# A change to a kernel

A Trainium2 kernel in raw Bass. Each change is traced through the code before it is run; then its result is given, and at the end why.

## The inputs

From the reference program:

~~~python
D_MODEL = 2048
BATCH = 1
SEQ = 256
DEPTH = 1
DEC_BATCH = 8
DEC_SEQ = 8
PAST_LEN = 2048
PAGE_SIZE = 128
N_HEADS_ATTN = 8
HEAD_DIM_QK = 64
HEAD_DIM_V = 2 * HEAD_DIM_QK
ATTN_WIDTH = N_HEADS_ATTN * HEAD_DIM_V
CONV_WIDTH = D_MODEL - ATTN_WIDTH
CONV_GROUPS = 8
CONV_KERNEL = 31
D_FF = 5632
D_PLE = 256
Q_BLOCK = 128
RMS_EPS = 1e-6
LN_EPS = 1e-5
NEG_INF = -1e30
QK_COLS = N_HEADS_ATTN * 2 * HEAD_DIM_QK
IN_COLS = 2 * QK_COLS + ATTN_WIDTH + 2 * CONV_WIDTH
POOL_NUM, POOL_DEN = 5, 4
kernel_name = "hymba_diffattn_conformer_step"
~~~

The reference program's inputs, by name, type and shape:

~~~text
x_prompt: float32 [1, 256, 2048]
x_sample: float32 [8, 8, 2048]
cache_k: float32 [1, 160, 128, 8, 128]
cache_v: float32 [1, 160, 128, 8, 128]
state_conv: float32 [1, 8, 30, 1024]
page_table: int32 [8, 16]
p_prompt: float32 [1, 1, 256, 256]
p_sample: float32 [1, 8, 8, 256]
g_ffn1: float32 [1, 2048]
w_ffn1_gate: float32 [1, 2048, 5632]
w_ffn1_up: float32 [1, 2048, 5632]
w_ffn1_down: float32 [1, 5632, 2048]
g_mix: float32 [1, 2048]
w_in: float32 [1, 2048, 5120]
lambda_q1: float32 [1, 64]
lambda_k1: float32 [1, 64]
lambda_q2: float32 [1, 64]
lambda_k2: float32 [1, 64]
g_subln: float32 [1, 128]
w_dw: float32 [1, 31, 1024]
b_dw: float32 [1, 1024]
g_conv_norm: float32 [1, 1024]
b_conv_norm: float32 [1, 1024]
w_out: float32 [1, 2048, 2048]
g_ffn2: float32 [1, 2048]
w_ffn2_gate: float32 [1, 2048, 5632]
w_ffn2_up: float32 [1, 2048, 5632]
w_ffn2_down: float32 [1, 5632, 2048]
g_ple: float32 [1, 2048]
w_ple_gate: float32 [1, 2048, 2048]
w_ple_proj: float32 [1, 256, 2048]
g_final: float32 [2048]
~~~

## The kernel

This version passes the check below. Parts that the changes do not touch are left out, as marked.

~~~python
from contextlib import ExitStack
import numpy as np
import concourse.bass as bass
from concourse import mybir
F32 = mybir.dt.float32
F32R = mybir.dt.float32r
I32 = mybir.dt.int32
ALU = mybir.AluOpType
ACT = mybir.ActivationFunctionType
AX = mybir.AxisListType
P = 128
D = 2048
SEQ = 256
NB = 8
TS = 8
NTOK = SEQ + NB * TS
KD = D // P
DFF = 5632
FPC = 4
CHUNKS = DFF // P // FPC
HEADS = 8
QD = 64
PAGE = 128
PAST = 2048
PAGES = PAST // PAGE
NPOOL = 160
TAPS = 31
HIST = TAPS - 1
TAP_STEPS = TAPS + 1
PLE_K = 2
RMS_EPS = 1e-6
LN_EPS = 1e-5
LAM_INIT = 0.2
MASKED = -1e32
SLAB = 16
RAW = 4
FFN_SLABS = 12
N_FFN = CHUNKS * FFN_SLABS
N_IN = 40
N_PRE = 8
N_WIN = N_IN - N_PRE
RING = 5
WBUF = 3
GROUPS = PAGES // 4
LAG = 2
FIRST_VALUES = GROUPS * LAG
QUARTERS = GROUPS * (NB + LAG)
POOL_TAPS = (27,) * 7 + (16,)
TAPPED = [sum(POOL_TAPS[:c]) for c in range(9)]
RESTED = [sum(TAPS - n + 1 for n in POOL_TAPS[:c]) for c in range(9)]
S_FFN1 = 0
S_IN = S_FFN1 + N_FFN
S_OUT = S_IN + N_PRE
S_FFN2 = S_OUT + KD
S_PLE = S_FFN2 + N_FFN
N_PLE = 2 + KD
SLABS_ALL = S_PLE + N_PLE
Y_PIECES = ((0, 2), (2, 5), (5, 9), (9, 13), (13, 16))
KV_SLOTS = PAGES // 2
N_KEYS = NB * TS
KCOLS = PAST + NB * TS
EV0 = 4
G_FFN1, G_MIX, G_FFN2, G_PLE, G_FINAL = (KD * i for i in range(5))
G_CN = KD * 5
B_CN = G_CN + 8
G_SUB = B_CN + 8
N_VEC = G_SUB + 1
CONV_AT = (10, 13, 16, 18, 21, 23, 26, 29)
MEAN_AT = tuple(t + 5 for t in CONV_AT)
TAPS_AT = tuple(tuple(range(max(CONV_AT[c] + 2, MEAN_AT[c - 1] if c else 0), MEAN_AT[c])) for c in range(8))
def tile_at(times, t):
    return times.index(t) if t in times else None
def taps_at(t):
    for c, quarters in enumerate(TAPS_AT):
        if t in quarters:
            n, i = len(quarters), quarters.index(t)
            first, end = TAPS * i // n, TAPS * (i + 1) // n
            cuts = [first + (end - first) * k // 5 for k in (0, 2, 3, 5)]
            return c, list(zip(cuts, cuts[1:])), i == n - 1
    return None
HEAD_AT = (11, 13, 16, 18, 21, 23, 26, 28)
def head_at(t):
    return HEAD_AT.index(t) if t in HEAD_AT else None
V_AT = {8: (0,), 9: (1,), 10: (2,), 11: (3,), 12: (4, 5), 13: (6,), 14: (7,)}
def slabs_at(t):
    if t < 8:
        return (t,)
    value, gate = tile_at(CONV_AT, t), tile_at(CONV_AT, t - 1)
    conv = (16 + 2 * value,) if value is not None else (17 + 2 * gate,) if gate is not None else ()
    return conv + tuple(8 + j for j in V_AT.get(t, ()))
PROC = [k for t in range(QUARTERS) for k in slabs_at(t)]
PROC_AT = {k: p for p, k in enumerate(PROC)}
assert sorted(PROC) == list(range(N_WIN))
def splits_at(t):
    return slabs_at(t)[1:] + slabs_at(t + 1)[:1] if t >= 8 else slabs_at(t + 1)[:1]
def ring_order():
    order = [("S", 0)]
    for t in range(QUARTERS):
        it, q = divmod(t, GROUPS)
        b = it - LAG
        if it < NB:
            order += [("K", KV_SLOTS * it + 2 * q + e) for e in range(2)]
        coming = splits_at(t)
        order += [("S", k) for k in coming[:1]]
        if t == QUARTERS - 2:
            order.append(("O", 0))
        if b >= 0:
            order += [("V", KV_SLOTS * b + 2 * q + e) for e in range(2)]
        order += [("S", k) for k in coming[1:]]
    return order
def score_order():
    order = [(b, q) for b in range(2) for q in range(GROUPS)] + [(b, "new") for b in range(2)]
    return order + [(b, g) for b in range(2, NB) for g in (*range(GROUPS), "new")]
SCORE_AT = {what: n for n, what in enumerate(score_order())}
ORDER = ring_order()
RING_AT = {what: n for n, what in enumerate(ORDER)}
OUT_SLOT = (1, 2, 3, 0)
assert RING_AT["O", 0] % RING == OUT_SLOT[0]
TURN_AT = {0: 0, 1: 1, "new": 2, 2: 3, 3: 4}
PARTS = 5
QBUF = 3
def hymba_step(nc, x_t, slabs_ffn1, slabs_in, slabs_out, slabs_ffn2, slabs_ple, k_pool, v_pool, pages,
               state_ext, p_t, vecs, dw, lams, y_t, k_t, v_tok, conv_p, conv_s):
    ctx = ExitStack()
    with ctx:
        arena_bytes = nc.sbuf_bytes_remaining - 64
        start = nc.sbuf_base
        arena_bytes -= arena_bytes % 64
        ctx.enter_context(nc.sbuf_tensor("arena", [P, arena_bytes // 4], F32))
        start = (start + 31) // 32 * 32
        at = [start]
        def place(name, shape, dt=F32, offset=None):
            size = int(np.prod(shape[1:])) * 4
            size = (size + 31) // 32 * 32
            if offset is None:
                offset = at[0]
                at[0] += size
            assert offset + size <= start + arena_bytes, (name, offset + size - start, arena_bytes)
            return nc.alloc_sbuf_tensor_at(name, shape, dt, offset=offset)
        h_at = at[0]
        h = place("h", [P, KD, NTOK])
        h_keep = nc.dram_tensor("h_keep", (P, KD, NTOK), F32, kind="Internal").ap()
        x_at = at[0]
        x_hi = place("x_hi", [P, KD, NTOK], F32R)
        x_lo = place("x_lo", [P, KD, NTOK], F32R)
        raw = [place(f"raw{i}", [P, SLAB * P]) for i in range(RAW)]
        w_at = at[0]
        w_hi = [place(f"w_hi{i}", [P, SLAB, P], F32R) for i in range(2)]
        w_lo = [place(f"w_lo{i}", [P, SLAB, P], F32R) for i in range(2)]
        mid_at = at[0]
        mid_hi = place("mid_hi", [P, FPC, NTOK], F32R)
        mid_lo = place("mid_lo", [P, FPC, NTOK], F32R)
        qk_at = at[0]
        qT = place("qT", [P, HEADS, NTOK])
        kT = place("kT", [P, HEADS, NTOK])
        v_at = at[0]
        vtok = place("vtok", [P, 3, HEADS * P])
        u_p = place("u_p", [P, 8, HIST + SEQ])
        u_s = place("u_s", [P, 8, NB, HIST + TS])
        oT = qT
        sig = [place(f"sig{i}", [P, NTOK]) for i in range(2)]
        tmp = [place(f"tmp{i}", [P, NTOK]) for i in range(2)]
        gated = place("gated", [P, NTOK])
        ssq = place("ssq", [P, NTOK])
        rms = ssq
        rinv = place("rinv", [P, NTOK])
        ident = place("ident", [P, P])
        ones = place("ones", [P, P])
        vec = place("vec", [P, N_VEC])
        wdw = place("wdw", [P, 8, TAPS + 1])
        eps = place("eps", [P, 2])
        slope_s = place("slope_s", [P, 1])
        odd_i = place("odd_i", [P, 1], I32)
        odd = place("odd", [P, 1])
        lam_row = place("lam_row", [1, 4, QD], offset=mid_at)
        lam_s = place("lam_s", [1, 8])
        neglam = place("neglam", [P, 1])
        g_sub8 = place("g_sub8", [P, 1])
        page_row = place("page_row", [1, NB * PAGES], I32)
        l_part = [place(f"l_part{i}", [P, 5]) for i in range(2)]
        l_sum = place("l_sum", [P, 1])
        l_inv = [place(f"l_inv{i}", [P, 1]) for i in range(2)]
        g_max = [place(f"g_max{i}", [P, 5]) for i in range(2)]
        g_top = place("g_top", [P, 5])
        neg_max = place("neg_max", [P, 1])
        e_bias = [place(f"e_bias{i}", [P, 5]) for i in range(2)]
        off_tab = place("off_tab", [P, 5])
        head_max = place("head_max", [P, 2, 2])
        head_sum = place("head_sum", [P, 2, 2])
        head_inv = place("head_inv", [P, 2, 2])
        head_c1 = place("head_c1", [P, 2])
        et_at = at[0]
        ET = [place(f"ET{i}", [P, 4, P]) for i in range(2)]
        ET_new = [place(f"ET_new{i}", [P, P]) for i in range(2)]
        wT_p = place("wT_p", [P, 3 * P])
        head_sq = place("head_sq", [P, SEQ])
        y_c = place("y_c", [P, NTOK])
        y_odd = place("y_odd", [P, SEQ])
        tap_s = [place(f"tap_s{i}", [P, NB, TS]) for i in range(2)]
        y_rest = place("y_rest", [P, NB, TS])
        y_s0 = place("y_s0", [P, NB, TS])
        x2_hi = place("x2_hi", [P, KD, NTOK], F32R, offset=qk_at)
        x2_lo = place("x2_lo", [P, KD, NTOK], F32R, offset=v_at)
        S = [place(f"S{i}", [P, KCOLS], offset=h_at + 4 * KCOLS * i) for i in range(2)]
        S_p = place("S_p", [P, 2, 3 * P], offset=h_at + 2 * KCOLS * 4)
        ring = raw + [place("raw4", [P, SLAB * P], offset=w_at + 3 * 4 * SLAB * P)]
        wh_at = [w_at + 4 * SLAB * P * i for i in (0, 2, 1)]
        wh_hi = [place(f"wh_hi{i}", [P, 8, P], F32R, offset=o) for i, o in enumerate(wh_at)]
        wh_lo = [place(f"wh_lo{i}", [P, 8, P], F32R, offset=o + 4 * 8 * P) for i, o in enumerate(wh_at)]
        def region(offset, end):
            cur = [offset]
            def put(name, shape, dt=F32):
                t = place(name, shape, dt, offset=cur[0])
                cur[0] += (int(np.prod(shape[1:])) * 4 + 31) // 32 * 32
                assert cur[0] <= end, name
                return t
            return put
# ... lines 218 to 243 left out
        bank = [ctx.enter_context(nc.psum_tensor(f"bank{i}", [P, 512], F32)) for i in range(8)]
        NORM = bank[7]
        K_BANK, T_BANK, E_BANK = bank[0], bank[2], bank[3]
        O_BANK = (bank[4], bank[1])
        D_BANK, G_BANK, H_BANK = bank[5], bank[6], bank[7]
        STATS = E_BANK[:, 2 * N_KEYS:2 * N_KEYS + NTOK]
        def sem(name):
            return ctx.enter_context(nc.semaphore(name))
# ... lines 252 to 314 left out
        comb_mm = sem("comb_mm")
        o_done = sem("o_done")
        h_scored = sem("h_scored")
        hs_done = sem("hs_done")
# ... lines 319 to 356 left out
        N_SMALL = 2
        def E(s):
            return s + 1 + EV0
        X_FFN1, X_IN, X_FFN2, X_PLE = (KD * i for i in range(4))
        X_OF = {0: X_FFN1, 1: X_IN, 2: X_FFN2, 3: X_PLE}
        GAINS = {0: G_FFN1, 1: G_MIX, 2: G_FFN2, 3: G_PLE}
        X_BUF = {0: (x_hi, x_lo), 1: (x_hi, x_lo), 2: (x2_hi, x2_lo), 3: (x_hi, x_lo)}
        OUT_ORDER = list(range(HEADS, KD)) + list(range(HEADS))
        S_PARTS = ((SEQ, NTOK - TS), (NTOK - TS, NTOK))
        XO = {"conv_a": 1, "heads_a": 2, "conv_b": 3, "sample_a": 4, "sample_b": 5}
        FIRST_USE = {HEADS + 4: "conv_b", 0: "sample_b"}
        def ring_full(what):
            n = RING_AT[what]
            return n % RING, 16 * (n // RING + 1)
        def window(b, head):
            flat = Qb[b % QBUF][:, :, :].rearrange("p h n -> p (h n)")
            at = 64 * (head // 2) + 16 * (head % 2)
            return flat[:, at:at + 32]
# ... lines 375 to 377 left out
            def slab(src, idx, s, slot, wait):
                if wait == "split":
                    sp.wait_ge(w_lo_done, s - RAW + 1)
                sp.dma_start(raw[slot][:, :], src[idx, :, :]).then_inc(raw_in[slot], 16)
# ... lines 382 to 398 left out
            def numbers(at):
                return [sp.value_load(page_row[0:1, 2 * at + e:2 * at + e + 1], min_val=0, max_val=NPOOL - 1)
                        for e in range(2)]
            def two_pages(pool, pages_, slot):
                for e, page in enumerate(pages_):
                    sp.dma_start(ring[slot][:, 1024 * e:1024 * e + 1024],
                                 pool[bass.ds(page, 1), :, :].rearrange("o p n -> (o p) n")
                                 ).then_inc(ring_in[slot][e], 16)
# ... lines 407 to 478 left out
                def add(n, u):
                    pool.wait_ge(sq_done, KD * norm + n + 1)
                    pool.wait_ge(ssq_done, KD * norm + n)
                    nc.gpsimd.tensor_tensor(ssq[:, :], ssq[:, :], tmp[u][:, :], ALU.add).then_inc(ssq_done, 1)
# ... lines 483 to 549 left out
                def spread(k):
                    return wdw[:, c, k:k + 1].unsqueeze(2).to_broadcast([P, NB, TS])
# ... lines 552 to 582 left out
        def _(act):
            def split_half(e):
                act.wait_ge(raw_in[0] if e else half_in, 16)
                src = raw[0][:, :].rearrange("p (k n) -> p k n", n=P)
                nc.scalar.copy(w_hi[0][:, 8 * e:8 * e + 8, :], src[:, 8 * e:8 * e + 8, :]
                               ).then_inc(w_hi_done if e else half_hi, 1)
            def split_next(base, i4, j):
                n = j + 1
                act.wait_ge(raw_in[n % 4], 16 * (base // 4 + i4 + n // 4 + 1))
                act.wait_ge(slab_done, base + 4 * i4 + j)
                nc.scalar.copy(w_hi[n % 2][:, :, :], raw[n % 4][:, :].rearrange("p (k n) -> p k n", n=P)
                               ).then_inc(w_hi_done, 1)
            def square(norm, n, buf):
                act.wait_ge(h_done, KD * norm + n + 1)
                if norm or n >= 2:
                    act.wait_ge(ssq_done, KD * norm + n - 1)
                nc.scalar.activation(tmp[buf][:, :], h[:, bass.ds(n, 1), :].rearrange("p o n -> p (o n)"),
                                     ACT.Square).then_inc(sq_done, 1)
            def root(norm):
                act.wait_ge(norm_mm, norm + 1)
                nc.scalar.activation(rms[:, :], NORM[:, 0:NTOK], ACT.Sqrt, bias=eps[:, 0:1],
                                     scale=1.0 / D).then_inc(rms_done, 1)
            def upper(norm, n):
                nc.scalar.activation(X_BUF[norm][0][:, bass.ds(n, 1), :].rearrange("p o n -> p (o n)"),
                                     h[:, bass.ds(n, 1), :].rearrange("p o n -> p (o n)"), ACT.Copy,
                                     scale=vec[:, bass.ds(GAINS[norm] + n, 1)]).then_inc(x_hi_done, 1)
            def squares(norm, d):
                for q in range(4):
                    square(norm, 4 * d + q, q % 2)
            def ffn_chunk(base, i, f_base, lag=None, norm_in=None, norm=None):
                s0 = base + FFN_SLABS * i
                def sigmoid(j):
                    if j < 8 and j % 2 == 0:
                        f = j // 2
                        act.wait_ge(gated_done, f_base + FPC * i + f + 1)
                        nc.scalar.activation(sig[f % 2][:, :], gated[:, :], ACT.Sigmoid).then_inc(sig_done, 1)
# ... lines 619 to 639 left out
            def ffn(base, f_base, norm, lag):
                ffn_chunk(base, 0, f_base, lag=lag, norm_in=norm - 1)
                with act.Fori(1, CHUNKS - 1) as i:
                    ffn_chunk(base, i, f_base)
                ffn_chunk(base, CHUNKS - 1, f_base, norm=norm)
# ... lines 645 to 662 left out
            def exp_tables():
                nc.scalar.preload_act_table_set("natural_log_exp_and_others")
            def sigmoid_tables():
                nc.scalar.preload_act_table_set("sigmoid_and_others")
            def half_up(n):
                slot, full = ring_full(("S", PROC[n // 2]))
                e = n % 2
                act.wait_ge(ring_in[slot][e], full)
                if n < WBUF:
                    act.wait_ge(slab_done, S_OUT - 1 if n < 2 else S_OUT)
                else:
                    act.wait_ge(half_mm, n - WBUF + 1)
                nc.scalar.copy(wh_hi[n % WBUF][:, :, :],
                               ring[slot][:, 1024 * e:1024 * e + 1024].rearrange("p (k n) -> p k n", n=P)
                               ).then_inc(wh_done, 1)
            def v_copy(j):
                act.wait_ge(v_turned, j + 1)
                nc.scalar.copy(vtok[:, :, P * j:P * j + P],
                               E_BANK[:, 0:3 * P].rearrange("p (a n) -> p a n", n=P)
                               ).then_inc(vtok_done, 1)
# ... lines 683 to 686 left out
                for g in groups:
                    cols = slice(512 * g, 512 * g + 512) if g < 4 else slice(PAST, KCOLS)
                    nc.scalar.activation(S[b % 2][:, cols], S[b % 2][:, cols], ACT.Exp,
                                         bias=e_bias[b % 2][:, g:g + 1],
                                         accum_out=l_part[b % 2][:, g:g + 1]).then_inc(exped, 1)
            def copy_ET(b, g):
                act.wait_ge(turned, PARTS * b + TURN_AT[g] + 1)
                if g == "new":
                    if b >= 2:
                        act.wait_ge(new_weighed, b - 1)
                    nc.scalar.copy(ET_new[b % 2][P - N_KEYS:P, :], T_BANK[P - N_KEYS:P, 0:P]).then_inc(et_done, 1)
                else:
                    if GROUPS * b + g >= 2:
                        act.wait_ge(v_used, KV_SLOTS * b + 2 * g - 2)
                    nc.scalar.copy(ET[g % 2][:, :, :], T_BANK[:, :].rearrange("p (a n) -> p a n", n=P)
                                   ).then_inc(et_done, 1)
            def out_read(b):
                act.wait_ge(v_used, KV_SLOTS * b + KV_SLOTS)
                act.wait_ge(new_weighed, b + 1)
                act.wait_ge(l_done, b + 1)
                if b:
                    act.wait_ge(comb_mm, b)
                nc.scalar.activation(O_n[:, :, :], O_BANK[b % 2][:, 0:2 * P].rearrange("p (s d) -> p s d", d=P),
                                     ACT.Copy, scale=l_inv[b % 2][:, :]).then_inc(o_read, 1)
            def head_exps(hd):
                act.wait_ge(h_maxed, 2 * hd + 2)
                for m in range(2):
                    nc.scalar.activation(S_p[:, m, 0:P], S_p[:, m, 0:P], ACT.Exp,
                                         bias=head_max[:, 0, m:m + 1], accum_out=head_sum[:, 0, m:m + 1])
                for m in range(2):
                    e = nc.scalar.activation(S_p[:, m, P:3 * P], S_p[:, m, P:3 * P], ACT.Exp,
                                             bias=head_max[:, 1, m:m + 1], accum_out=head_sum[:, 1, m:m + 1])
                e.then_inc(h_exped, 1)
            def head_copy(hd):
                act.wait_ge(h_turned, hd + 1)
                if hd:
                    act.wait_ge(h_pv, hd)
                nc.scalar.copy(wT_p[:, :], G_BANK[:, 0:3 * P]).then_inc(h_wT, 1)
            def head_out(hd):
                act.wait_ge(h_pv, hd + 1)
                if hd:
                    act.wait_ge(sub_done, hd)
                nc.scalar.activation(head_sq[:, :], H_BANK[:, 0:SEQ], ACT.Square).then_inc(sub_sqd, 1)
                nc.scalar.copy(oT[:, hd, 0:SEQ], H_BANK[:, 0:SEQ]).then_inc(h_o, 1)
            def head_root(hd):
                act.wait_ge(sub_mm, hd + 1)
                nc.scalar.activation(head_sq[:, :], G_BANK[:, 0:SEQ], ACT.Ln, bias=eps[:, 0:1],
                                     scale=1.0 / P).then_inc(sub_log, 1)
                act.wait_ge(sub_log, hd + 1)
                nc.scalar.activation(head_sq[:, :], head_sq[:, :], ACT.Exp, scale=-0.5).then_inc(sub_r, 1)
            def conv_square(c):
                act.wait_ge(ln_d, c + 1)
                nc.scalar.activation(sig[1][:, :], tmp[1][:, :], ACT.Square).then_inc(ln_sq, 1)
            def conv_root(c):
                act.wait_ge(var_mm, c + 1)
                if c:
                    act.wait_ge(ln_z, c)
                nc.scalar.activation(rms[:, :], STATS, ACT.Ln, bias=eps[:, 1:2],
                                     scale=1.0 / P).then_inc(ln_log, 1)
                act.wait_ge(ln_log, c + 1)
                nc.scalar.activation(rms[:, :], rms[:, :], ACT.Exp, scale=-0.5).then_inc(ln_r, 1)
            def conv_sigmoid(c):
                act.wait_ge(ln_z, c + 1)
                nc.scalar.activation(sig[1][:, :], tmp[1][:, :], ACT.Sigmoid, bias=vec[:, B_CN + c:B_CN + c + 1]
                                     ).then_inc(ln_sig, 1)
            def glu_sigmoid(c):
                act.wait_ge(conv_read, 2 * c + 2)
                if c:
                    act.wait_ge(u_done, c)
                nc.scalar.activation(sig[0][:, :], gated[:, :], ACT.Sigmoid).then_inc(glu_sig, 1)
            def sample_square(part):
                act.wait_ge(o_done, (NB - 1, NB)[part])
                c0, c1 = S_PARTS[part]
                nc.scalar.activation(s_norm[part][:, :, :], oT[:, :, c0:c1], ACT.Square).then_inc(s_sqd, 1)
            def sample_root(part, out):
                act.wait_ge(s_mm, part + 1)
                n = HEADS * (S_PARTS[part][1] - S_PARTS[part][0])
                flat = s_norm[part][:, :, :].rearrange("p h n -> p (h n)")
                nc.scalar.activation(flat, out[:, 0:n], ACT.Ln, bias=eps[:, 0:1], scale=1.0 / P).then_inc(s_log, 1)
                act.wait_ge(s_log, part + 1)
                nc.scalar.activation(flat, flat, ACT.Exp, scale=-0.5).then_inc(s_r, 1)
            def conv_upper(c0, c1, name):
                act.wait_ge(half_mm, 2 * N_WIN)
                act.wait_ge(ln_done, c1)
                nc.scalar.copy(x_hi[:, HEADS + c0:HEADS + c1, 0:SEQ], u_p[:, c0:c1, 0:SEQ])
                nc.scalar.copy(x_hi[:, HEADS + c0:HEADS + c1, SEQ:NTOK].rearrange("p k (s t) -> p k s t", t=TS),
                               u_s[:, c0:c1, :, 0:TS]).then_inc(xo_hi, 1)
            def heads_upper(h0, h1, name):
                act.wait_ge(half_mm, 2 * N_WIN)
                act.wait_ge(sub_done, h1)
                nc.scalar.copy(x_hi[:, h0:h1, 0:SEQ], oT[:, h0:h1, 0:SEQ]).then_inc(xo_hi, 1)
            def sample_upper(part, name):
                c0, c1 = S_PARTS[part]
                act.wait_ge(s_done, part + 1)
                nc.scalar.copy(x_hi[:, 0:HEADS, c0:c1], oT[:, :, c0:c1]).then_inc(xo_hi, 1)
            def slab_upper(j):
                act.wait_ge(raw_in[OUT_SLOT[j]], 16 * (S_OUT // 4 + 1))
                act.wait_ge(half_mm, 2 * N_WIN)
                if j:
                    act.wait_ge(v_used, KV_SLOTS * NB)
                nc.scalar.copy(w_hi[j][:, :, :], raw[OUT_SLOT[j]][:, :].rearrange("p (k n) -> p k n", n=P)
                               ).then_inc(w_hi_done, 1)
            exp_tables()
            half_up(0)
            half_up(1)
            for t in range(FIRST_VALUES):
                for k in splits_at(t):
                    half_up(2 * PROC_AT[k])
                    half_up(2 * PROC_AT[k] + 1)
            exp_scores(0, (0, 1, 4, 2, 3))
            for t in range(FIRST_VALUES, QUARTERS - GROUPS):
                it, q = divmod(t, GROUPS)
                b = it - LAG
                value, gate, glued = (tile_at(CONV_AT, t - n) for n in range(3))
                meant, scaled_c, swished = (tile_at(MEAN_AT, t - n) for n in range(3))
                begun_head, turned_head, ended_head = head_at(t), head_at(t - 1), head_at(t - 2)
                first = [2 * PROC_AT[k] + e for k in splits_at(t)[:1] for e in range(2)]
                second = [2 * PROC_AT[k] + e for k in splits_at(t)[1:] for e in range(2)]
                if q == 0 and b >= 2:
                    out_read(b - 1)
                if first:
                    half_up(first[0])
                copy_ET(b, q)
                if t - 1 in V_AT:
                    v_copy(V_AT[t - 1][-1])
                if t == FIRST_VALUES + 7:
                    out_read(0)
                if turned_head is not None:
                    head_exps(turned_head)
                if ended_head is not None:
                    head_out(ended_head)
                exp_scores(it - 1, ((0,), (1, 4), (2,), (3,))[q])
                if meant is not None:
                    conv_square(meant)
                if ended_head is not None:
                    head_root(ended_head)
                if first:
                    half_up(first[1])
                if q == 1:
                    copy_ET(b, "new")
                if turned_head is not None:
                    head_copy(turned_head)
                if gate is not None or scaled_c is not None:
                    sigmoid_tables()
                    if scaled_c is not None:
                        conv_sigmoid(scaled_c)
                    if gate is not None:
                        glu_sigmoid(gate)
                    exp_tables()
                if len(V_AT.get(t, ())) == 2:
                    v_copy(V_AT[t][0])
                if meant is not None:
                    conv_root(meant)
                for n in second:
                    half_up(n)
                if t == 32:
                    conv_upper(0, 4, "conv_a")
                if t == 33:
                    heads_upper(0, HEADS, "heads_a")
            b = NB - 1
            out_read(b - 1)
            copy_ET(b, 0)
            copy_ET(b, 1)
            copy_ET(b, "new")
            conv_upper(4, 8, "conv_b")
            copy_ET(b, 2)
            sample_square(0)
            slab_upper(0)
            copy_ET(b, 3)
            sample_root(0, G_BANK)
            sample_upper(0, "sample_a")
            out_read(b)
            sample_square(1)
            sample_root(1, H_BANK)
            sample_upper(1, "sample_b")
            slab_upper(1)
            def out_tile(i, j):
                n = 4 * i + j + 1
                if n in (2, 3):
                    act.wait_ge(raw_in[OUT_SLOT[n]], 16 * (S_OUT // 4 + 1))
                    act.wait_ge(slab_done, S_OUT + n - 1)
                    nc.scalar.copy(w_hi[n % 2][:, :, :], raw[OUT_SLOT[n]][:, :].rearrange("p (k n) -> p k n", n=P)
                                   ).then_inc(w_hi_done, 1)
                elif n > 3:
                    split_next(S_OUT, i, j)
                act.wait_ge(h_done, KD * 2 + 4 * i + j + 1)
                upper(2, 4 * i + j)
                square(2, 4 * i + j, j % 2)
            act.wait_ge(stored, 16 * 3)
            for n in range(KD):
                out_tile(n // 4, n % 4)
            act.wait_ge(p_in, 16)
            nc.scalar.copy(p_hi[:, :, :], p_raw[:, :, :]).then_inc(p_hi_done, 1)
            ffn(S_FFN2, 44, 3, 0)
            for j in range(2):
                split_next(S_PLE, 0, j)
                if j == 0:
                    squares(3, 3)
            def scaled(n):
                act.wait_ge(h_done, KD * 4 + n + 1)
                nc.scalar.activation(h_g[:, bass.ds(n, 1), :].rearrange("p o n -> p (o n)"),
                                     h[:, bass.ds(n, 1), :].rearrange("p o n -> p (o n)"), ACT.Copy,
                                     scale=vec[:, bass.ds(G_FINAL + n, 1)]).then_inc(hg_done, 1)
            def gates(i, first, last):
                s0 = S_PLE + 2 + 4 * i
                def gate(j):
                    act.wait_ge(evacuated, E(s0 + j))
                    nc.scalar.activation(sig[j % 2][:, :], gated[:, :], ACT.Sigmoid).then_inc(sig_done, 1)
                for j in range(4):
                    n = j + 3
                    if not (last and j == 3):
                        act.wait_ge(raw_in[n % 4], 16 * (S_PLE // 4 + i + n // 4 + 1))
                        act.wait_ge(slab_done, s0 + j)
                        nc.scalar.copy(w_hi[n % 2][:, :, :], raw[n % 4][:, :].rearrange("p (k n) -> p k n", n=P)
                                       ).then_inc(w_hi_done, 1)
                    if first and j == 1:
                        root(3)
                        gate(0)
                    elif not (first and j == 0):
                        square(4, 4 * i + j - 1, (j - 1) % 2)
                    if first and j == 1:
                        square(4, 0, 0)
                    if not (first and j == 0):
                        gate(j)
                        if not (last and j == 3):
                            scaled(4 * i + j - 1)
            gates(0, True, False)
            with act.Fori(1, 3) as i:
                gates(i, False, False)
            gates(3, False, True)
            exp_tables()
            square(4, KD - 1, 1)
            scaled(KD - 2)
            scaled(KD - 1)
            act.wait_ge(norm_mm, 5)
            nc.scalar.activation(rms[:, :], NORM[:, 0:NTOK], ACT.Ln, bias=eps[:, 0:1], scale=1.0 / D
                                 ).then_inc(rms_done, 1)
            act.wait_ge(rms_done, 5)
            nc.scalar.activation(rinv[:, :], rms[:, :], ACT.Exp, scale=-0.5).then_inc(r_done, 1)
        @block.vector
        def _(dve):
            vt = nc.vector
            def split_next(base, i4, j):
                n = j + 1
                dve.wait_ge(w_hi_done, base + 4 * i4 + j + 2)
                split(n)
            def split(n):
                vt.tensor_tensor(w_lo[n % 2][:, :, :], raw[n % 4][:, :].rearrange("p (k n) -> p k n", n=P),
                                 w_hi[n % 2][:, :, :].bitcast(F32), ALU.subtract).then_inc(w_lo_done, 1)
            def split_half(e):
                src = raw[0][:, :].rearrange("p (k n) -> p k n", n=P)
                dve.wait_ge(w_hi_done if e else half_hi, 1)
                vt.tensor_tensor(w_lo[0][:, 8 * e:8 * e + 8, :], src[:, 8 * e:8 * e + 8, :],
                                 w_hi[0][:, 8 * e:8 * e + 8, :].bitcast(F32), ALU.subtract
                                 ).then_inc(w_lo_done if e else half_lo, 1)
            def tile_of(t, n):
                return t[:, bass.ds(n, 1), :].rearrange("p o n -> p (o n)")
            def lower(norm, n):
                hi, lo = X_BUF[norm]
                dve.wait_ge(x_hi_done, X_OF[norm] + n + 1)
                vt.scalar_tensor_tensor(out=tile_of(lo, n), in0=tile_of(h, n),
                                        scalar=vec[:, bass.ds(GAINS[norm] + n, 1)],
                                        in1=tile_of(hi, n).bitcast(F32), op0=ALU.mult, op1=ALU.subtract
                                        ).then_inc(x_done, 1)
            def invert(norm):
                dve.wait_ge(rms_done, norm + 1)
                vt.reciprocal(rinv[:, :], rms[:, :]).then_inc(r_done, 1)
                dve.wait_ge(r_done, norm + 1)
# ... lines 955 to 1008 left out
            def ffn(base, f_base, norm, lag):
                ffn_chunk(base, 0, f_base, lag=lag, norm_in=norm - 1)
                with dve.Fori(1, CHUNKS - 1) as i:
                    ffn_chunk(base, i, f_base)
                ffn_chunk(base, CHUNKS - 1, f_base, norm=norm)
# ... lines 1014 to 1033 left out
            def query_tile(i, j):
                dve.wait_ge(slab_done, S_IN + 4 * i + j + 1)
                vt.scalar_tensor_tensor(out=tile_of(qT, 4 * i + j), in0=bank[j][:, 0:NTOK], scalar=QD ** -0.5,
                                        in1=rinv[:, :], op0=ALU.mult, op1=ALU.mult).then_inc(evacuated, 1)
# ... lines 1038 to 1110 left out
            def out_store(b):
                dve.wait_ge(comb_mm, b + 1)
                at = N_KEYS * (b % 2)
                vt.tensor_copy(oT[:, :, SEQ + TS * b:SEQ + TS * b + TS].rearrange("p (j s) q -> p s j q", s=2),
                               E_BANK[:, at:at + N_KEYS].rearrange("p (s j q) -> p s j q", s=2, q=TS)
                               ).then_inc(o_done, 1)
            def read_k(j):
                dve.wait_ge(half_mm, 2 * PROC_AT[j] + 2)
                vt.tensor_tensor(kT[:, j, :], (G_BANK if j % 2 else D_BANK)[:, 0:NTOK], rinv[:, :], ALU.mult
                                 ).then_inc(k_read, 1)
            def read_v(j):
                dve.wait_ge(half_mm, 2 * PROC_AT[8 + j] + 2)
                if j:
                    dve.wait_ge(v_turned, j)
                vt.tensor_tensor(v_buf[:, :], E_BANK[:, 0:NTOK], rinv[:, :], ALU.mult).then_inc(v_read, 1)
            def read_value(c):
                dve.wait_ge(half_mm, 2 * PROC_AT[16 + 2 * c] + 2)
                vt.tensor_tensor(tmp[0][:, :], D_BANK[:, 0:NTOK], rinv[:, :], ALU.mult).then_inc(conv_read, 1)
            def read_gate(c):
                dve.wait_ge(half_mm, 2 * PROC_AT[17 + 2 * c] + 2)
                vt.tensor_tensor(gated[:, :], D_BANK[:, 0:NTOK], rinv[:, :], ALU.mult).then_inc(conv_read, 1)
# ... lines 1132 to 1144 left out
                def w(k):
                    return wdw[:, c, k:k + 1]
                def u(k):
                    return u_p[:, c, k:k + SEQ]
# ... lines 1149 to 1160 left out
            def conv_center(c):
                dve.wait_ge(mean_mm, c + 1)
                if c:
                    dve.wait_ge(ln_done, c)
                vt.scalar_tensor_tensor(out=tmp[1][:, :], in0=STATS, scalar=-1.0 / P, in1=y_c[:, :],
                                        op0=ALU.mult, op1=ALU.add).then_inc(ln_d, 1)
            def conv_scale(c):
                dve.wait_ge(ln_r, c + 1)
                vt.scalar_tensor_tensor(out=tmp[1][:, :], in0=tmp[1][:, :], scalar=vec[:, G_CN + c:G_CN + c + 1],
                                        in1=rms[:, :], op0=ALU.mult, op1=ALU.mult).then_inc(ln_z, 1)
# ... lines 1171 to 1204 left out
            def head_scale(hd):
                dve.wait_ge(sub_r, hd + 1)
                dve.wait_ge(h_o, hd + 1)
                o = oT[:, hd, 0:SEQ]
                vt.scalar_tensor_tensor(out=o, in0=o, scalar=g_sub8[:, :], in1=head_sq[:, :],
                                        op0=ALU.mult, op1=ALU.mult).then_inc(sub_done, 1)
            def sample_scale(part):
                c0, c1 = S_PARTS[part]
                dve.wait_ge(s_r, part + 1)
                vt.scalar_tensor_tensor(out=oT[:, :, c0:c1], in0=oT[:, :, c0:c1], scalar=g_sub8[:, :],
                                        in1=s_norm[part][:, :, :], op0=ALU.mult, op1=ALU.mult).then_inc(s_done, 1)
# ... lines 1216 to 1234 left out
            def sample_added(c):
                dve.wait_ge(s_tapped, TAPPED[c + 1])
                dve.wait_ge(s_rest, RESTED[c + 1] - 1)
                ys = y_c[:, SEQ:NTOK].rearrange("p (s t) -> p s t", t=TS)
                vt.tensor_tensor(ys, y_s[c % 2][:, :, :], y_rest[:, :, :], ALU.add).then_inc(s_rest, 1)
            def heads_lower(h0, h1, name):
                dve.wait_ge(xo_hi, XO[name])
                vt.tensor_tensor(x_lo[:, h0:h1, 0:SEQ], oT[:, h0:h1, 0:SEQ],
                                 x_hi[:, h0:h1, 0:SEQ].bitcast(F32), ALU.subtract).then_inc(xo_lo, 1)
            def sample_lower(part, name):
                c0, c1 = S_PARTS[part]
                dve.wait_ge(xo_hi, XO[name])
                vt.tensor_tensor(x_lo[:, 0:HEADS, c0:c1], oT[:, :, c0:c1], x_hi[:, 0:HEADS, c0:c1].bitcast(F32),
                                 ALU.subtract).then_inc(xo_lo, 1)
            def slab_lower(j):
                dve.wait_ge(w_hi_done, S_OUT + j + 1)
                vt.tensor_tensor(w_lo[j][:, :, :], raw[OUT_SLOT[j]][:, :].rearrange("p (k n) -> p k n", n=P),
                                 w_hi[j][:, :, :].bitcast(F32), ALU.subtract).then_inc(w_lo_done, 1)
# ... lines 1253 to 1255 left out
            dve.wait_ge(h_kept, 16)
            for t in range(FIRST_VALUES):
                it, q = divmod(t, GROUPS)
                if t < 7:
                    read_scores(it, q)
# ... lines 1261 to 1270 left out
            dve.wait_ge(consts, 2)
            for t in range(FIRST_VALUES, QUARTERS - GROUPS):
                it, q = divmod(t, GROUPS)
                b = it - LAG
                value, gate, glued = (tile_at(CONV_AT, t - n) for n in range(3))
                meant, scaled_c, swished = (tile_at(MEAN_AT, t - n) for n in range(3))
                begun_head, turned_head, ended_head = head_at(t), head_at(t - 1), head_at(t - 2)
                first = [2 * PROC_AT[k] + e for k in splits_at(t)[:1] for e in range(2)]
                second = [2 * PROC_AT[k] + e for k in splits_at(t)[1:] for e in range(2)]
                new_scores = q == GROUPS - 1 and it < NB
                double = len(V_AT.get(t, ())) == 2
                tapped_c, ranges, ends = taps_at(t) or (None, (), False)
                if meant is not None:
                    sample_added(meant)
                if t - 1 in V_AT:
                    read_v(V_AT[t - 1][-1])
                if scaled_c is not None:
                    conv_scale(scaled_c)
# ... lines 1289 to 1316 left out
                if double:
                    read_v(V_AT[t][0])
                for n in second[:1]:
                    half_low(n)
# ... lines 1321 to 1415 left out
        def _(pe):
            mm = nc.tensor.matmul
            def three(out, w2, t, xh, xl, start, stop):
                mm(out, w_hi[w2][:, t, :], xh, start=start, stop=False)
                mm(out, w_hi[w2][:, t, :], xl, start=False, stop=False)
                return mm(out, w_lo[w2][:, t, :], xh, start=False, stop=stop)
# ... lines 1422 to 1431 left out
            def sum_features(norm):
                pe.wait_ge(ssq_done, KD * norm + KD)
                mm(NORM[:, 0:NTOK], ones[:, :], ssq[:, :], start=True, stop=True).then_inc(norm_mm, 1)
# ... lines 1435 to 1460 left out
            def ffn(base, f_base, norm, lag):
                ffn_chunk(base, 0, f_base, norm, lag)
                with pe.Fori(1, CHUNKS) as i:
                    ffn_chunk(base, i, f_base, norm, lag)
# ... lines 1465 to 1479 left out
            def pages_of(slot):
                return ring[slot][:, :].rearrange("p (g h k) -> p g h k", g=2, h=HEADS)
            def arrived(what):
                slot, full = ring_full(what)
                for e in range(2):
                    pe.wait_ge(ring_in[slot][e], full)
                return pages_of(slot)
# ... lines 1487 to 1495 left out
            def k_slab(j):
                if j >= 2:
                    pe.wait_ge(k_read, j - 1)
                for e in range(2):
                    half_of(2 * PROC_AT[j] + e, (G_BANK if j % 2 else D_BANK)[:, 0:NTOK])
            def v_half(j, e):
                if e == 0 and j:
                    pe.wait_ge(vtok_done, j)
                half_of(2 * PROC_AT[8 + j] + e, E_BANK[:, 0:NTOK])
            def conv_half(k, e):
                if e == 0:
                    c, gate = divmod(k - 2 * HEADS, 2)
                    if c == 0 and not gate:
                        pe.wait_ge(k_read, HEADS)
                    else:
                        pe.wait_ge(conv_read, 2 * c + gate)
                half_of(2 * PROC_AT[k] + e, D_BANK[:, 0:NTOK])
            def any_half(k, e):
                if k < 2 * HEADS:
                    v_half(k - HEADS, e)
                else:
                    conv_half(k, e)
            def v_turn(j):
                pe.wait_ge(v_read, j + 1)
                for a, t0 in enumerate((0, P, NTOK - P)):
                    e = nc.tensor.transpose(E_BANK[:, P * a:P * a + P], v_buf[:, t0:t0 + P], ident[:, :])
                e.then_inc(v_turned, 1)
            def score(b, q):
                if q == 0:
                    pe.wait_ge(qb_ready, 2 * b + 2)
                if SCORE_AT[b, q]:
                    pe.wait_ge(s_read, SCORE_AT[b, q])
                for e2 in range(2):
                    keys = arrived(("K", KV_SLOTS * b + 2 * q + e2))
                    for odd_head in range(2):
                        for j in range(4):
                            head = 2 * j + odd_head
                            e = mm(K_BANK[32 * j:32 * j + 32, 256 * e2:256 * e2 + 256], window(b, head),
                                   keys[:, :, head, :], start=odd_head == 0, stop=odd_head == 1)
                    e.then_inc(k_used, 1)
            def score_new(b):
                pe.wait_ge(s_read, SCORE_AT[b, "new"])
                pe.wait_ge(k_read, HEADS)
                for odd_head in range(2):
                    for j in range(4):
                        head = 2 * j + odd_head
                        e = mm(K_BANK[32 * j:32 * j + 32, 0:N_KEYS], window(b, head), kT[:, head, SEQ:NTOK],
                               start=odd_head == 0, stop=odd_head == 1)
                e.then_inc(new_scored, 1)
            def turn(b, g):
                n = PARTS * b + TURN_AT[g]
                pe.wait_ge(exped, n + 1)
                if n:
                    pe.wait_ge(et_done, n)
                if g == "new":
                    e = nc.tensor.transpose(T_BANK[:, 0:P], S[b % 2][:, KCOLS - P:KCOLS], ident[:, :])
                else:
                    for i in range(4):
                        at = 512 * g + P * i
                        e = nc.tensor.transpose(T_BANK[:, P * i:P * i + P], S[b % 2][:, at:at + P], ident[:, :])
                e.then_inc(turned, 1)
            def weigh(b, g):
                if g == 0 and b >= 2:
                    pe.wait_ge(o_read, b - 1)
                pe.wait_ge(et_done, PARTS * b + TURN_AT[g] + 1)
                for e2 in range(2):
                    values = arrived(("V", KV_SLOTS * b + 2 * g + e2))
                    for i in range(2):
                        first = g == 0 and e2 == 0 and i == 0
                        last = g == 3 and e2 == 1 and i == 1
                        for j in range(4):
                            e = mm(O_BANK[b % 2][32 * j:32 * j + 32, 0:2 * P], ET[g % 2][:, 2 * e2 + i, 32 * j:32 * j + 32],
                                   values[:, i, 2 * j:2 * j + 2, :], start=first, stop=last, skip_group_check=True)
                    e.then_inc(v_used, 1)
            def weigh_new(b):
                pe.wait_ge(et_done, PARTS * b + TURN_AT["new"] + 1)
                pe.wait_ge(vtok_done, HEADS)
                for j in range(4):
                    e = mm(O_BANK[b % 2][32 * j:32 * j + 32, 0:2 * P], ET_new[b % 2][P - N_KEYS:P, 32 * j:32 * j + 32],
                           vtok[P - N_KEYS:P, 2, 2 * P * j:2 * P * j + 2 * P], start=False, stop=False,
                           skip_group_check=True)
                e.then_inc(new_weighed, 1)
            def combine(b):
                pe.wait_ge(o_read, b + 1)
                pe.wait_ge(ln_log, sum(m < GROUPS * max(b + 1 + LAG, 2 * LAG) for m in MEAN_AT))
                if b == 0:
                    pe.wait_ge(cchain, 20)
                if b >= 2:
                    pe.wait_ge(o_done, b - 1)
                for odd_head in range(2):
                    at = N_KEYS * (b % 2) + 32 * odd_head
                    e = mm(E_BANK[:, at:at + 32], O_n[:, odd_head, :],
                           comb[:, odd_head, :, :].rearrange("p j q -> p (j q)"), start=True, stop=True)
                e.then_inc(comb_mm, 1)
            def head_scores(hd):
                if hd == 0:
                    pe.wait_ge(k_read, HEADS)
                    pe.wait_ge(cchain, 6)
                else:
                    pe.wait_ge(sub_log, hd)
                    pe.wait_ge(h_o, hd)
                for m, out in enumerate((G_BANK, H_BANK)):
                    rows = slice(QD * m, QD * m + QD)
                    for cols, keys_n, qs in ((0, P, 0), (P, 2 * P, P)):
                        e = mm(out[:, cols:cols + keys_n], qT[rows, hd, qs:qs + P], kT[rows, hd, 0:keys_n],
                               start=True, stop=True)
                e.then_inc(h_scored, 1)
            def head_turn(hd):
                pe.wait_ge(h_w, hd + 1)
                for i in range(3):
                    e = nc.tensor.transpose(G_BANK[:, P * i:P * i + P], S_p[:, 0, P * i:P * i + P], ident[:, :])
                e.then_inc(h_turned, 1)
            def head_values(hd):
                pe.wait_ge(h_wT, hd + 1)
                pe.wait_ge(vtok_done, hd + 1)
                v = [vtok[:, t, P * hd:P * hd + P] for t in range(2)]
                mm(H_BANK[:, 0:P], v[0], wT_p[:, 0:P], start=True, stop=True)
                mm(H_BANK[:, P:2 * P], v[0], wT_p[:, P:2 * P], start=True, stop=False)
                mm(H_BANK[:, P:2 * P], v[1], wT_p[:, 2 * P:3 * P], start=False, stop=True).then_inc(h_pv, 1)
            def head_sum(hd):
                pe.wait_ge(sub_sqd, hd + 1)
                mm(G_BANK[:, 0:SEQ], ones[:, :], head_sq[:, :], start=True, stop=True).then_inc(sub_mm, 1)
            def conv_mean(c):
                pe.wait_ge(tapped, TAP_STEPS * c + TAP_STEPS)
                pe.wait_ge(s_rest, RESTED[c + 1])
                pe.wait_ge(vtok_done, HEADS)
                if c:
                    pe.wait_ge(ln_log, c)
                    pe.wait_ge(o_done, MEAN_AT[c] // GROUPS - LAG)
                mm(STATS, ones[:, :], y_c[:, :], start=True, stop=True).then_inc(mean_mm, 1)
            def conv_var(c):
                pe.wait_ge(ln_sq, c + 1)
                mm(STATS, ones[:, :], sig[1][:, :], start=True, stop=True).then_inc(var_mm, 1)
            def sample_sum(part, out):
                pe.wait_ge(s_sqd, part + 1)
                sq = s_norm[part][:, :, :].rearrange("p h n -> p (h n)")
                mm(out[:, 0:HEADS * (S_PARTS[part][1] - S_PARTS[part][0])], ones[:, :], sq, start=True, stop=True
                   ).then_inc(s_mm, 1)
            for t in range(FIRST_VALUES):
                if t == 7:
                    k_slab(t)
                score(*divmod(t, GROUPS))
                if t < 7:
                    k_slab(t)
            score_new(0)
            score_new(1)
            for t in range(FIRST_VALUES, QUARTERS - GROUPS):
                it, q = divmod(t, GROUPS)
                b = it - LAG
                value, gate, glued = (tile_at(CONV_AT, t - n) for n in range(3))
                meant, scaled_c, swished = (tile_at(MEAN_AT, t - n) for n in range(3))
                begun_head, turned_head, ended_head = head_at(t), head_at(t - 1), head_at(t - 2)
                slabs = slabs_at(t)
                if it < NB:
                    score(it, q)
                if q == 0 and b >= 2:
                    combine(b - 1)
                turn(b, q)
                if t - 1 in V_AT:
                    v_turn(V_AT[t - 1][-1])
                if ended_head is not None:
                    head_values(ended_head)
                if slabs:
                    any_half(slabs[0], 0)
                    if ended_head is not None:
                        head_sum(ended_head)
                if meant is not None:
                    conv_mean(meant)
                if slabs:
                    any_half(slabs[0], 1)
                if q == GROUPS - 1 and it < NB:
                    score_new(it)
                if t == FIRST_VALUES + 7:
                    weigh_new(0)
                    weigh_new(1)
                weigh(b, q)
                if ended_head is not None and not slabs:
                    head_sum(ended_head)
                if begun_head is not None:
                    head_scores(begun_head)
                if turned_head is not None:
                    head_turn(turned_head)
                if q == 1:
                    turn(b, "new")
                if q == 2 and b >= 2:
                    weigh_new(b)
                if len(V_AT.get(t, ())) == 2:
                    v_turn(V_AT[t][0])
                if meant is not None:
                    conv_var(meant)
                if t == FIRST_VALUES + 7:
                    combine(0)
                if len(slabs) == 2:
                    for e in range(2):
                        any_half(slabs[1], e)
            b = NB - 1
            combine(b - 1)
            turn(b, 0)
            turn(b, 1)
            weigh(b, 0)
            turn(b, "new")
            turn(b, 2)
            weigh(b, 1)
            weigh_new(b)
            turn(b, 3)
            sample_sum(0, G_BANK)
            weigh(b, 2)
            weigh(b, 3)
            for j in range(4):
                pe.wait_ge(w_lo_done, S_OUT + j + 1)
                if j == 0:
                    pe.wait_ge(s_read, PARTS * NB)
                    pe.wait_ge(xo_lo, XO["conv_a"])
                elif j == 2:
                    pe.wait_ge(et_done, PARTS * NB)
                for n, k in enumerate(OUT_ORDER):
                    if j == 0:
                        if n == 2:
                            combine(NB - 1)
                        if k in FIRST_USE:
                            pe.wait_ge(xo_lo, XO[FIRST_USE[k]])
                        if n == 6:
                            sample_sum(1, H_BANK)
                    e = three(bank[j][:, 0:NTOK], j % 2, k, x_hi[:, k, :], x_lo[:, k, :], n == 0, n == KD - 1)
                e.then_inc(slab_done, 1)
            with pe.Fori(1, 4) as i:
                for j in range(4):
                    pe.wait_ge(evacuated, E(S_OUT + 4 * i + j - 4))
                    dense(S_OUT + 4 * i + j, j, j, order=OUT_ORDER)
            ffn(S_FFN2, 44, 2, 0)
            pe.wait_ge(p_done, 1)
            for t in range(2):
                pe.wait_ge(w_lo_done, S_PLE + t + 1)
                for q in range(8):
                    if t:
                        pe.wait_ge(proj_read, q + 1)
                    elif q % 4 == 0:
                        pe.wait_ge(evacuated, E(S_PLE - 2 + q // 4))
                    for k in range(PLE_K):
                        e = three(bank[q][:, 0:NTOK], t % 2, PLE_K * q + k, p_hi[:, k, :], p_lo[:, k, :],
                                  k == 0, k == PLE_K - 1)
                    if q < 7:
                        e.then_inc(proj_mm, 1)
                e.then_inc(slab_done, 1)
            for j in range(4):
                pe.wait_ge(proj_read, 8 + j + 1)
                dense(S_PLE + 2 + j, j, j, x_base=X_PLE if j == 0 else None)
                if j == 0:
                    pe.wait_ge(proj_read, 16)
                    sum_features(3)
            with pe.Fori(1, 4) as i:
                for j in range(4):
                    s = S_PLE + 2 + 4 * i + j
                    pe.wait_ge(evacuated, E(s - 4))
# ... lines 1750 to 1754 left out
def blocks(w, rows, cols):
    return w.reshape(rows, P, cols, P).transpose(0, 2, 1, 3)
def as_slab(b):
    return np.ascontiguousarray(np.moveaxis(b, -3, -2)).reshape(*b.shape[:-3], P, SLAB * P)
# ... lines 1759 to 1767 left out
def per_tile(v):
    return v.reshape(-1, P).T
def kernel(**inp):
# ... lines 1771 to 1774 left out
    def feature_major(prompt, sample, tiles):
        t = np.concatenate([prompt.reshape(SEQ, -1), sample.reshape(ns, -1)], 0)
        return np.ascontiguousarray(t.T.reshape(tiles, P, NTOK).transpose(1, 0, 2))
# ... lines 1778 to 1810 left out
    args = {k: nc.dram_tensor(k, v.shape, mybir.dt.from_np(v.dtype), kind="ExternalInput").ap()
            for k, v in arrays.items()}
    args |= {k: nc.dram_tensor(k, s, F32, kind="ExternalOutput").ap() for k, s in outs.items()}
# ... lines 1814 to 1825 left out
~~~

## The check

Each version is built for the chip and then run in the instruction-level simulator with its race detector on. The run must end, and the outputs must be finite and agree with the reference within bounds. A version can fail by a data race, a semaphore race, a deadlock, NaN or inf, wrong values, a read of memory that it has not written, or a refusal by the build. The simulator fills memory that was never written with NaN and refuses most reads of bytes that still belong to an earlier tile. The race detector takes semaphore waits and drains, with what follows from them, as order. Queue order serves between TensorE's matmuls and transposes, except in the row-tile case below; on another engine it does not order a compute instruction's write after an earlier compute instruction's read, whatever the distance. It also counts as data races, when nothing orders them, two engines on one PSUM bank and 32-partition quadrant, reads included; two matmuls from different row tiles of one tiling mode into one bank and quadrant; and two Pool instructions in which different Q7 cores both read or both write the same 16 partitions, the cores being counted from each operand's start partition. A wait on an engine's compute instruction covers its earlier compute instructions. Most reads of SBUF or PSUM bytes last written under another tensor's name are refused, padding included.

## Change 1, to the kernel above

~~~diff
--- before.py
+++ after.py
@@ -65,7 +65,7 @@
 B_CN = G_CN + 8
 G_SUB = B_CN + 8
 N_VEC = G_SUB + 1
-CONV_AT = (10, 13, 16, 18, 21, 23, 26, 29)
+CONV_AT = (12, 15, 17, 19, 22, 24, 26, 29)
 MEAN_AT = tuple(t + 5 for t in CONV_AT)
 TAPS_AT = tuple(tuple(range(max(CONV_AT[c] + 2, MEAN_AT[c - 1] if c else 0), MEAN_AT[c])) for c in range(8))
 def tile_at(times, t):
@@ -81,7 +81,7 @@
 HEAD_AT = (11, 13, 16, 18, 21, 23, 26, 28)
 def head_at(t):
     return HEAD_AT.index(t) if t in HEAD_AT else None
-V_AT = {8: (0,), 9: (1,), 10: (2,), 11: (3,), 12: (4, 5), 13: (6,), 14: (7,)}
+V_AT = {8: (0,), 9: (1,), 10: (2, 3), 11: (4,), 12: (5,), 13: (6,), 14: (7,)}
 def slabs_at(t):
     if t < 8:
         return (t,)
~~~

### Trace

1. Hunk one: `CONV_AT` becomes (12,15,17,19,22,24,26,29), so `MEAN_AT` becomes (17,20,22,24,27,29,31,34). It moves `TAPS_AT`, `D_BANK` slabs, `STATS` in `E_BANK`, and the counts behind `ln_log` and `o_done`. Hunk two: `V_AT` doubles at t=10 (2,3) instead of t=12 (4,5). It moves `E_BANK` columns 0:384, `vtok_done` and, with hunk one, `PROC` and `ORDER`.

2. Slab table. New `slabs_at`: 8:(8), 9:(9), 10:(10,11), 11:(12), 12:(16,13), 13:(17,14), 14:(15), 15:(18), up to 30:(31). Gaps in `CONV_AT` are at least 2, so no value meets a gate, and the sort assertion over 32 slabs holds. `splits_at` lists slabs in `PROC` order. Item totals before ("O",0) are unchanged, so its slot assertion holds.

3. Double at t=10. PE does both halves of slab 10, `weigh(0,2)`, `v_turn(2)`, then slab 11. `v_half(3,0)` waits `vtok_done` 3. ACT issues `v_copy(2)` before `for n in second`; `half_up` of slab 12's second half needs slab 11's first half, which follows that copy. DVE places `read_v(2)` before the second `half_low`. No cycle appears.

4. Single V slabs. At t=13, slab 14 waits `vtok_done` 6, given by `v_copy(5)` early that quarter. At t=14, slab 15 is first and waits 7, after `v_turn(6)` and `v_copy(6)`. At t=11, slab 12 waits 4, from `v_copy(3)`. These counts meet.

5. Could `combine(0)` at t=15 overwrite V data? Its `ln_log` count over m<16 drops from 1 to 0, removing the wait that followed the statistics. PE issues `weigh_new(0)` earlier in that quarter with `pe.wait_ge(vtok_done, HEADS)`, covering all eight copies out of `E_BANK`; statistics have not begun. `combine(1)` at t=16 also waits 0, with no mean yet issued. What orders `out_store(0)` against it is left out, but the removed `ln_log` wait was already met before `combine(0)` and could not supply that order.

6. Does `conv_mean(0)`, now at 17, collide with an `out_store` read? Its `o_done` wait is under `if c`, and combines 0 and 1 now precede it. It waits `s_rest` at `RESTED[1]` = 5. `sample_added(0)` makes the fifth increment, at the head of DVE's t=17 body. The check lets that wait cover earlier DVE instructions. The `out_store` calls are left out. Still, the passing schedule had a mean at 28 waiting `o_done` 5, before `conv_center(5)` on DVE; so `out_store(4)` sits no later than t=28, the quarter of its combine. The same placement puts `out_store(1)` by t=16, ahead of `sample_added(0)`, and the read is ordered.

7. Later means against combines. At t=20, `combine(2)` waits `ln_log` 1, and `conv_mean(1)` then waits `o_done` 3. At 24 the counts are 3 and 4. At 28 `combine(4)` waits 5; at 32, 7; at 36, 8. Each `ln_log` increment follows the ACT read of `STATS`, and DVE's centre read precedes it through `ln_d`, `ln_sq` and `var_mm`.

8. New coincidence: mean and gate together at 20 and 27. PE issues the gate's second half after `conv_mean`. ACT's `conv_square` needs `ln_d`, while `glu_sigmoid` needs `conv_read`; neither holds back the `conv_mean` inputs. Buffers differ: `sig[0]`, `gated` against `sig[1]`, `tmp[1]`.

9. Could DVE stall at 20 or 24? `conv_mean` waits `out_store`; `read_gate` (20) or `read_value` (24) waits the half after `conv_mean`. A cycle needs the slab read ahead of `out_store` on DVE. That order is left out. In PE order `combine` comes near the top and the slab half later, so a matching DVE order has no cycle, but this is not shown.

10. Taps. New `TAPS_AT`: 14–16, 17–19, 20–21, 22–23, 24–26, 27–28, 29–30, 31–33. All are nonempty and disjoint, two-quarter windows existed before, and each starts no earlier than `u_done`'s quarter. Consecutive means two apart put `swished` and `meant` together, as formerly at 23; `conv_center` waits `ln_done`.

11. Tail. `conv_upper(0,4)` at 32 needs `ln_done` 4; swish 3 falls at 26. Tiles 6 and 7 keep their times, so the tail keeps its counts. `head_values(0)` at 13 needs `vtok_done` 1.

12. Forecast: a pass. The riskiest access is `conv_mean(0)` writing `E_BANK` after two combines, closed by `pe.wait_ge(s_rest, RESTED[c + 1])`. The remaining doubt is the unseen DVE order of step 9, which would give a deadlock.

Verdict before the run: it passes the check (chance of passing: 70 in 100).

### Result

The version deadlocked.

~~~text
DeadlockException: Deadlock detected!
simulate(): machine quiescent with 44 timeline(s) still parked — deadlock:
  core 0 I-13017: parked on SemWait { wait: SyncWait { sync_type: semaphore, id: 207, ant_name: Some("sub_sqd"), wait_mode: sem_ge_imm, wait_value: Some(2), wait_reg: None }, receive_overhead_ns: 29 }
  core 0 I-13034
~~~

## Trying a fix

The printed wait is for `sub_sqd` at 2; its printed waiter is `head_sum(1)` on PE. The message is cut after I-13034. Head 1 begins at 13, so it ends at t=15. The new `CONV_AT` puts value slab 18 at t=15, where `slabs` used to be empty. PE therefore runs `head_sum(1)` between the slab's halves, before `weigh_new(0)`, instead of after `weigh`. On ACT, `out_read(0)` stands before `head_out(1)` and waits `new_weighed` 1. `head_out(1)` gives `sub_sqd` 2, so each engine waits for the other. One repair is to let `head_out(1)` issue before ACT waits for `weigh_new(0)`. Moving `out_read(0)` behind it keeps the new slab times. The later `out_read` calls need weights from earlier quarters, so they do not repeat the slip.

~~~diff
--- before.py
+++ after.py
@@ -810,10 +810,10 @@
                 if t - 1 in V_AT:
                     v_copy(V_AT[t - 1][-1])
-                if t == FIRST_VALUES + 7:
-                    out_read(0)
                 if turned_head is not None:
                     head_exps(turned_head)
                 if ended_head is not None:
                     head_out(ended_head)
+                if t == FIRST_VALUES + 7:
+                    out_read(0)
                 exp_scores(it - 1, ((0,), (1, 4), (2,), (3,))[q])
                 if meant is not None:
~~~

`head_out(1)` needs `h_pv` 2, which PE gives before `head_sum(1)`, and `sub_done` 1. The passing version already needed that count before `combine(0)`. PE then reaches `weigh_new(0)`, `out_read(0)` proceeds, and `combine(0)` finds `o_read` 1. No count or space changes. A second fault may have been hidden: at 20 and 24 a mean waits for `out_store` while a slab half follows it, and that DVE order is left out. A pass remains likelier. Chance of passing: 73 in 100.

The patched version passed the check.

The run confirms the cycle at t=15 and shows no second fault in the check; it was not run on a chip. The patch cures the fault and keeps both changed tables. It gives up issuing `out_read(0)` ahead of the waits in `head_out(1)`. Moving both `weigh_new` calls ahead of `head_sum` on PE is another place, untried. "The later `out_read` calls need weights from earlier quarters" is false for the last, `out_read(7)`: it needs `weigh(7, 3)` from the same tail, but its `sample_square(0)` is already issued.

## Why change 1 failed

The deciding rule comes from the code's queue order and waits: an engine cannot pass its own blocked wait, so a one-off wait also holds back each later instruction of its queue.

Before the change the branch `if ended_head is not None and not slabs:` protected these lines: it placed `head_sum(1)` after both `weigh_new` calls.

A chip would likely hang too (not run): the PSUM page of the Trainium skill calls ScalarE's queue strict FIFO and has matmuls in program order.

The trace in hindsight. No step compared the ScalarE and PE orders at t=15. Step 2 gave the new slab list, which has a slab there, and step 5 placed `weigh_new(0)` in that quarter, but both left out that `ended_head` is 1 there. Step 2 tested the list for value/gate clashes and slot counts, not for the printed `if slabs:` and `not slabs` branches.

Step 8 checked coincidences of mean with gate only, not of slab with ended head. Step 5's remark that the `ln_log` wait "was already met before `combine(0)`" holds: before the change `combine(0)` waited for the same count as `combine(1)`, so the wait at `combine(1)` could not order `out_store(0)` before it.

Step 6's doubt about `conv_mean(0)` brought no race: the patched version leaves its waits as they were and passed. Step 9's suspected DVE cycle is not the reported one; the patched version keeps the same slab and mean times and ran to the end.

To carry over. When a schedule table changes, find each step whose list turns from empty to non-empty or back, and where code branches on that, list both engines' new orders with their waits beside any one-off action at the same step.
